# A change to a kernel

A Trainium2 kernel in raw Bass. Each change is traced through the code before it is run; then its result is given, and at the end why.

## The inputs

From the reference program:

~~~python
D_MODEL = 2048
BATCH = 1
SEQ = 256
DEPTH = 1
RMS_EPS = 1e-6
ATTN_HEADS = 16
ATTN_HEAD_DIM = 128
Q_LORA = 512
KV_LORA = 256
IDX_HEADS = 16
IDX_DIM = 64
INDEX_TOPK = 256
Q_BLOCK = 128
SSM_EXPAND = 2
SSM_INNER = SSM_EXPAND * D_MODEL
SSM_HEAD_DIM = 64
SSM_HEADS = SSM_INNER // SSM_HEAD_DIM
SSM_GROUPS = 8
SSM_HEADS_PER_GROUP = SSM_HEADS // SSM_GROUPS
SSM_STATE = 128
SSM_CONV = 4
SSM_CONV_DIM = SSM_INNER + 2 * SSM_GROUPS * SSM_STATE
SSM_CHUNK = 256
PEER_HEADS = 8
PEER_NKEYS = 128
PEER_EXPERTS = PEER_NKEYS * PEER_NKEYS
PEER_KEY_DIM = 128
PEER_TOPK = 16
PEER_BLOCK = 128
IN_WIDTHS = (Q_LORA, KV_LORA, IDX_DIM, IDX_HEADS, SSM_INNER, SSM_CONV_DIM, SSM_HEADS, D_MODEL, D_MODEL)
IN_WIDTH = sum(IN_WIDTHS)
IN_OFFSETS = tuple(int(o) for o in np.cumsum(IN_WIDTHS)[:-1])
kernel_name = "hybrid_dsa_mamba2_peer_block"
_drawn_inputs = setup_inputs
def setup_inputs(seed: int = 0) -> dict:
    key = jax.random.key(seed)
    ks = jax.random.split(key, 26)
    L = DEPTH
    f32 = jnp.float32
    def nrm(k, shape, fan_in):
        return jax.random.normal(k, shape, f32) * (fan_in ** -0.5)
    def gain(k, n):
        return 1.0 + 0.02 * jax.random.normal(k, (L, n), f32)
    dt0 = jnp.exp(jax.random.uniform(ks[13], (L, SSM_HEADS), f32, minval=float(np.log(1e-3)), maxval=float(np.log(1e-1))))
    return {
        "x": jax.random.normal(ks[0], (BATCH, SEQ, D_MODEL), f32),
        "g_norm1": gain(ks[1], D_MODEL),
        "w_in": nrm(ks[2], (L, D_MODEL, IN_WIDTH), D_MODEL),
        "g_cq": gain(ks[3], Q_LORA),
        "g_ckv": gain(ks[4], KV_LORA),
        "w_uq": nrm(ks[5], (L, Q_LORA, ATTN_HEADS * ATTN_HEAD_DIM), Q_LORA),
        "w_ukv": nrm(ks[6], (L, KV_LORA, ATTN_HEADS * 2 * ATTN_HEAD_DIM), KV_LORA),
        "g_qn": gain(ks[7], ATTN_HEAD_DIM),
        "g_kn": gain(ks[8], ATTN_HEAD_DIM),
        "w_iq": nrm(ks[9], (L, Q_LORA, IDX_HEADS * IDX_DIM), Q_LORA),
        "w_o_attn": nrm(ks[10], (L, ATTN_HEADS * ATTN_HEAD_DIM, D_MODEL), ATTN_HEADS * ATTN_HEAD_DIM),
        "conv_w": nrm(ks[11], (L, SSM_CONV, SSM_CONV_DIM), SSM_CONV),
        "conv_b": 0.02 * jax.random.normal(ks[12], (L, SSM_CONV_DIM), f32),
        "dt_bias": dt0 + jnp.log(-jnp.expm1(-dt0)),
        "a_log": jnp.log(jax.random.uniform(ks[14], (L, SSM_HEADS), f32, minval=1.0, maxval=16.0)),
        "d_skip": 1.0 + 0.1 * jax.random.normal(ks[15], (L, SSM_HEADS), f32),
        "g_ssm": gain(ks[16], SSM_INNER),
        "w_o_ssm": nrm(ks[17], (L, SSM_INNER, D_MODEL), SSM_INNER),
        "w_out": nrm(ks[18], (L, D_MODEL, D_MODEL), D_MODEL),
        "g_norm2": gain(ks[19], D_MODEL),
        "w_peer_q": nrm(ks[20], (L, D_MODEL, PEER_HEADS * 2 * PEER_KEY_DIM), D_MODEL),
        "peer_keys": nrm(ks[21], (L, PEER_HEADS, 2, PEER_NKEYS, PEER_KEY_DIM), PEER_KEY_DIM),
        "peer_u": nrm(ks[22], (L, PEER_EXPERTS, D_MODEL), D_MODEL),
        "peer_v": nrm(ks[23], (L, PEER_EXPERTS, D_MODEL), PEER_HEADS),
    }
def setup_inputs(seed=0):
    import zlib
    import numpy as np
    out = dict(_drawn_inputs(seed))
    spreads = {}
    factors = {'g_cq': 3.142,
     'g_ckv': 5.605,
     'g_qn': 6.281,
     'g_kn': 7.519,
     'g_ssm': 16.726,
     'conv_b': 3.958,
     'g_norm2': 7.468}
    for name, (base, spread) in spreads.items():
        noise = np.random.default_rng([zlib.crc32(name.encode()), seed]).standard_normal(out[name].shape)
        drawn = base * np.exp(spread * noise) if base else spread * noise
        out[name] = __import__('jax').numpy.asarray(drawn.astype(out[name].dtype))
    for name, factor in factors.items():
        out[name] = (out[name] * factor).astype(out[name].dtype)
    return out
~~~

## The kernel

This version passes the check below. Parts that the changes do not touch are left out, as marked.

~~~python
from contextlib import ExitStack
import concourse.bass as bass
from concourse import mybir
ALU = mybir.AluOpType
ACT = mybir.ActivationFunctionType
# ... lines 6 to 11 stand in the diff
BANK = 512
PIECE_KC = 2
RING = 4
AHEAD = RING - 1
# ... lines 16 to 21 stand in the diff
EPS = 1e-6
RSQRT_MAGIC = float(0x5F3759DF)
class Steps:
    def __init__(self, eng, sem):
        self.eng, self.sem, self.n, self.offset = eng, sem, 0, 0
    def mark(self, instruction):
        instruction.then_inc(self.sem, 1)
        self.n += 1
        return self.n
    def wait(self, n=None):
        self.eng.wait_ge(self.sem, self.offset + (self.n if n is None else n))
    def wait_apart(self, passed):
        self.wait()
        self.eng.sem_inc(passed, 1)
    def enter(self, index, per_trip, first=0):
        self.n -= first * per_trip
        self.start, self.per = self.n, per_trip
        self.offset, self.first = index * per_trip, first
# ... lines 40 to 42 left out
def hybrid_block(nc, x, g_norm1, w_in, g_cq, g_ckv, w_uq, w_ukv, g_qn, g_kn, w_iq, w_o_attn,
                 conv_w, conv_b, dt_bias, a_log, d_skip, g_ssm, w_o_ssm, w_out,
                 g_norm2, w_peer_q, peer_keys, peer_u, peer_v, out):
    T, D = x.shape[1], x.shape[2]
    NT = T // P
    KC = D // P
# ... lines 49 to 54 left out
    SH = dt_bias.shape[1]
    INNER = g_ssm.shape[1]
    SG = 8
    GH = SH // SG
    SHD = INNER // SH
# ... lines 60 to 62 left out
    TAPS = conv_w.shape[1]
    PH = peer_keys.shape[1]
    NK = peer_keys.shape[3]
    PK = 16
# ... lines 67 to 87 left out
    n_all = n_pq + 4 * KP
    assert all(n % RING == 0 for n in (n_idx, n_attn, J_P, n_ya, n_ssm, G_P, n_wout, n_pq, n_all))
    IN2 = KVL + IDXD + IDXH + SH
    def width_of(at):
        return BANK if at.per or at.k >= n_idx else (QL, IN2)[(at.k - n_first) // KP]
# ... lines 93 to 99 stand in the diff
        top[0] += (size + 31) // 32 * 32
# ... lines 101 to 115 stand in the diff
    rq_i = sb("rq_i", [P, 16], I32)
# ... lines 117 to 122 stand in the diff
    act_hi = sb("act_hi", [P, KC, T], F32R)
    act_lo = sb("act_lo", [P, KC, T], F32R)
    w_raw = sb("w_raw", [P, RING, PIECE_KC, BANK])
# ... lines 126 to 128 left out
    r_bc = top[0]
    bc_t = sb("bc_t", [P, 2 * SG, T])
    r_after_bc = top[0]
# ... lines 132 to 156 left out
    top[0] = r_qi
# ... lines 158 to 160 left out
    top[0] = r_attn_end
# ... lines 162 to 164 left out
    top[0] = r_after_bc
# ... lines 166 to 170 left out
    top[0] = r_attn_end
    ckvn = sb("ckvn", [P, NT, KVL])
    kidx2 = sb("kidx2", [P, NT, 2, IDXD])
    sp = sb("sp", [P, 8, NT * SH])
    x_junk2 = sb("x_junk2", [P, D])
    qi_lo = sb("qi_lo", [P, IDXH * IDXD // P, T], F32R)
    top[0] = r_after_bc
# ... lines 178 to 180 left out
    r_after_y = top[0]
# ... lines 182 to 195 left out
    UNITS = NT * PH
    top[0] = r_after_y
    x1 = sb("x1", [P, NT, D])
    r_keys = top[0]
    keys = sb("keys", [P, 2 * PH, P])
    top[0] = r_keys
    h2 = sb("h2", [P, NT, D])
    keys_t = sb("keys_t", [P, 2 * PH, NK])
    r_late = top[0]
    top[0] = r_bc
    gain2 = sb("gain2", [P, D])
    sq2 = sb("sq2", [P, NT, BANK])
    top[0] -= 4 * NT * BANK
    qp = sb("qp", [P, 2, 4, T])
# ... lines 210 to 215 stand in the diff
    top_f = sb("top_f", [P, 2, PK])
    cand = sb("cand", [P, PK, PK])
    pair_i = sb("pair_i", [P, PK], U32)
# ... lines 219 to 244 stand in the diff
        acc = [ctx.enter_context(nc.psum_tensor(f"acc{i}", [P, 2, BANK], F32)) for i in "AB"]
        A, B = acc
        small = ctx.enter_context(nc.psum_tensor("small", [P, 2, BANK], F32))
        pair_d = ctx.enter_context(nc.psum_tensor("pair_d", [P, 2, BANK], F32))
# ... lines 249 to 251 left out
        w_used = sem("w_used")
        acc_free_act = sem("acc_free_act")
        acc_free_dve = sem("acc_free_dve")
        small_full = sem("small_full")
# ... lines 256 to 302 left out
        h2_ready = sem("h2_ready")
        unit_ids = sem("unit_ids")
        top_ready = sem("top_ready")
        gate_exp = sem("gate_exp")
        u_landed = [sem(f"u_landed{i}") for i in range(U_RING)]
        v_landed = [sem(f"v_landed{i}") for i in range(V_RING)]
        u_free = sem("u_free")
        v_free = sem("v_free")
        v_ids = sem("v_ids")
# ... lines 312 to 318 stand in the diff
        U_first = 9
        U_idx = U_first + 4
# ... lines 321 to 326 left out
        G_U, G_ACT, G_DVE = 12, 10, 2
        sf_act_g, sf_dve_g = sf_act_j + J * J_ACT, sf_dve_j + J * J_DVE
        U_late = U_ssm + SG * G_U
# ... lines 330 to 336 left out
        af_dve_l, af_act_l = af_dve_g + 5 * SG, af_act_g + 2 * SG
        N_CONSTS = 7
        CQ_AT = (4, 5)
        FIRST_TOP = KP
        TOP_TICKS = 3
# ... lines 342 to 347 stand in the diff
                    + sum(m % RING == k % RING and m <= k for m in gates))
        class At:
# ... lines 350 to 372 left out
        def _(sp):
# ... lines 374 to 424 left out
                        piece(n + 3 * KP + 2 * d + k, 2 * d + k, w_o_ssm, g * BANK + k * PIECE_KC * P, d * BANK)
            for base, w in ((n_wout, w_out), (n_pq, w_peer_q)):
# ... lines 427 to 436 stand in the diff
            def select(t, pattern, base, channel, fill):
                steps.wait()
                return pool.affine_select(out=t, in_=t, pattern=pattern, compare_op=ALU.is_ge, fill=fill,
                                          base=base, channel_multiplier=channel)
            steps.mark(pool.memset(ident[:, :], 0.0))
            steps.mark(pool.memset(tri[:, :], 1.0))
            steps.mark(pool.memset(ones[:, :], 1.0))
# ... lines 444 to 450 stand in the diff
            steps.mark(select(tri[:, :], [[1, P]], 0, -1, 0.0))
            for t in range(NT):
                steps.mark(select(causal[:, t, :], [[-1, T]], t * P, 1, -FAR))
# ... lines 454 to 460 stand in the diff
                pool.tensor_copy(cum_rhs0[:, i, :], t[:, :]).then_inc(consts, 1)
            for i in range(2):
# ... lines 463 to 466 left out
            with pool.Fori(0, J) as j:
                pool.wait_ge(acc_free_dve, j * J_AD + af_dve_j)
                pool.tensor_copy(conv_g[:, :, :], taps[:, :, bass.ds(j * 4 + XC, 4)]).then_inc(conv_g_ready, 1)
# ... lines 470 to 473 left out
            steps.wait()
# ... lines 475 to 496 left out
            for d in range(4):
                cols = slice(d * BANK, (d + 1) * BANK)
                pool.wait_ge(acc_free_dve, af_dve_l - 4 + d + 1)
                steps.mark(pool.tensor_tensor(yb[:, :, cols], yb[:, :, cols], gate_b[:, :, cols], ALU.mult))
                steps.wait()
                pool.tensor_tensor(ya[:, :, cols], ya[:, :, cols], yb[:, :, cols], ALU.add).then_inc(mixed, 1)
            pool.wait_ge(small_free_dve, sf_dve_l)
            pool.wait_ge(acc_free_dve, af_dve_l)
            for t in range(NT):
                pool.dma_start(x1[:, t, :], x[0, t * P:(t + 1) * P, :]).then_inc(late_landed[0], 16)
            pool.dma_start(keys[:, :, :], peer_keys[0].rearrange("h c k d -> k (h c) d")).then_inc(late_landed[1], 16)
            pool.dma_start(gain2[:, :], g_norm2[0:1, :].broadcast_to([P, D])).then_inc(late_landed[2], 16)
            def gather_u(u, k):
                n = PK * u + k
                if n >= U_RING:
# ... lines 512 to 518 stand in the diff
                if n >= V_RING:
# ... lines 520 to 526 stand in the diff
                pool.wait_ge(unit_ids, u + 1)
                for k in range(PK):
                    gather_u(u, k)
            pool.wait_ge(w_used, n_all)
            pool.wait_ge(h2_ready, NT)
            pool.wait_ge(small_full, U_late + 20 + 4 * NT)
            for u in range(UNITS):
                if u + LEAD < UNITS:
                    pool.wait_ge(unit_ids, u + LEAD + 1)
                pool.wait_ge(v_ids, u + 1)
                for k in range(PK):
                    if u + LEAD < UNITS:
                        gather_u(u + LEAD, k)
                    gather_v(u, k)
        @block.scalar
        def _(act):
            def split(at):
                slot = at.k % RING
                act.wait_ge(raw_landed[slot], at.landed())
                if at.per or at.k >= RING:
                    act.wait_ge(w_used, at.count(1 - RING))
                w = width_of(at)
                act.activation(w_hi[:, slot, :, 0:w], w_raw[:, slot, :, 0:w], ACT.Copy).then_inc(hi_split, 1)
# ... lines 550 to 552 left out
            def full(u):
                act.wait_ge(small_full, u + 1)
            def turn_hi(u, bank, dst, gain, first):
                full(u)
                for i in range(2):
                    ins = act.activation(dst[:, first + i, :], small[:, bank, i * T:(i + 1) * T], ACT.Copy,
                                         scale=1.0 if gain is None else gain[:, first + i:first + i + 1])
# ... lines 560 to 750 left out
            for n in range(4 * KP):
# ... lines 752 to 755 left out
                if b == 1 and k < 2:
                    for r in (2 * k, 2 * k + 1):
                        full(U_late + 8 + r)
                        act.activation(keys_t[:, 4 * r:4 * r + 4, :].rearrange("p c k -> p (c k)"),
                                       small[:, r % 2, :], ACT.Copy).then_inc(small_free_act, 1)
                if b and k in X1_AT:
# ... lines 762 to 768 stand in the diff
                for g in range(4):
                    for i in range(4):
                        ins = act.activation(v_eid[i * GROUP:(i + 1) * GROUP, u, :, g],
                                             eid[g * GROUP:(g + 1) * GROUP, u, 4 * i:4 * i + 4], ACT.Copy)
                ins.then_inc(v_ids, 1)
            def query_scores(b):
                for t in range(NT):
                    full(U_late + 20 + NT * b + t)
                    act.activation(sc[t][:, 4 * b:4 * b + 4, :].rearrange("p c k -> p (c k)"),
                                   small[:, t, :], ACT.Copy, scale=rstd[:, t:t + 1]).then_inc(small_free_act, 1)
            for n in range(4 * KP):
# ... lines 780 to 789 left out
                if k == KP - 1:
                    done(act, At(n_pq + n))
                    act.activation(qp[:, b % 2].rearrange("p c t -> p (c t)"),
                                   (A if b % 2 == 0 else B)[:, :, :].rearrange("p b n -> p (b n)"),
                                   ACT.Copy).then_inc(acc_free_act, 1)
            query_scores(3)
# ... lines 796 to 807 stand in the diff
            def split(at):
                slot = at.k % RING
# ... lines 810 to 816 left out
            def step(instruction):
                steps.mark(instruction)
                steps.wait()
# ... lines 820 to 1088 left out
            for n in range(4 * KP):
# ... lines 1090 to 1095 left out
                if k == KP - 1:
# ... lines 1097 to 1100 left out
                    dve.tensor_tensor(x1[:, :, cols], x1[:, :, cols], (A, B)[b % 2][:, :, :],
                                      ALU.add).then_inc(acc_free_dve, 1)
            def top_experts(u, between):
                t, h = u // PH, u % PH
                def wait():
                    steps.wait_apart(dve_passed)
                flat = cand[:, :, :].rearrange("p i j -> p (i j)")
                def best16(vals, idxs, tables):
                    for k in range(2):
                        e = slice(8 * k, 8 * k + 8)
                        for v, tb in zip(vals, tables):
                            steps.mark(dve.max(v[:, e], tb))
                        wait()
                        for v, ix, tb in zip(vals, idxs, tables):
                            steps.mark(dve.max_index(ix[:, e], v[:, e], tb))
                            if k == 0:
# ... lines 1117 to 1124 stand in the diff
                steps.mark(dve.tensor_copy(top_f[:, :, :], top_i[:, :, :]))
# ... lines 1126 to 1133 stand in the diff
                steps.wait()
                step(dve.tensor_copy(pair_f[:, :, :], pair_hl[:, :, :]))
# ... lines 1136 to 1165 stand in the diff
                for g in range(4):
                    tokens = slice(g * GROUP, (g + 1) * GROUP)
                    for i in range(4):
# ... lines 1169 to 1182 stand in the diff
                    ticked[0] += 1
            ticked = [0]
# ... lines 1185 to 1208 left out
            dotted = [4]
# ... lines 1210 to 1216 left out
            dotted = [12]
            def two_more():
                some_dots(0, dotted[0], 2)
                dotted[0] += 2
# ... lines 1221 to 1241 stand in the diff
                slot = at.k % RING
                pe.wait_ge(lo_split, at.count(1))
# ... lines 1244 to 1266 left out
            def transpose_to(out, in_, n=P):
                return pe.transpose(out, in_, ident[0:n, 0:n])
# ... lines 1269 to 1514 left out
            for n in range(4 * KP):
# ... lines 1516 to 1523 left out
                if k == 0 and b >= 2:
                    pe.wait_ge(acc_free_act, af_act_l + b - 1)
                piece(At(n_pq + n), BANK, (A, B)[b % 2], q_act_hi, q_act_lo, PIECE_KC * k, k == 0, k == KP - 1, True)
                if n < 2:
                    turn_x1(6 + n)
                if k == SCORES_AT and b:
# ... lines 1530 to 1539 stand in the diff
                    for c in range(4):
                        ps = ((A, B), (small, pair_d))[t][c // 2]
# ... lines 1542 to 1549 stand in the diff
_OUTS = [((1, 256, 2048), "float32")]
def kernel(**inputs):
    import numpy as _np
# ... lines 1553 to 1557 left out
    for name in _INS:
        a = _np.ascontiguousarray(inputs[name])
        arrays[f"in_{name}_dram"] = a
        args.append(nc.dram_tensor(f"in_{name}_dram", a.shape, _mybir.dt.from_np(a.dtype), kind="ExternalInput").ap())
    for i, (shape, dtype) in enumerate(_OUTS):
        dt = _mybir.dt.from_np(_np.dtype(dtype))
        args.append(nc.dram_tensor(f"out_{i}_dram", shape, dt, kind="ExternalOutput").ap())
# ... lines 1565 to 1568 left out
~~~

## The check

Each version is built for the chip and then run in the instruction-level simulator with its race detector on. The run must end, and the outputs must be finite and agree with the reference within bounds. A version can fail by a data race, a semaphore race, a deadlock, NaN or inf, wrong values, a read of memory that it has not written, or a refusal by the build. The simulator fills memory that was never written with NaN and refuses most reads of bytes that still belong to an earlier tile. The race detector takes semaphore waits and drains, with what follows from them, as order. Queue order serves between TensorE's matmuls and transposes, except in the row-tile case below; on another engine it does not order a compute instruction's write after an earlier compute instruction's read, whatever the distance. It also counts as data races, when nothing orders them, two engines on one PSUM bank and 32-partition quadrant, reads included; two matmuls from different row tiles of one tiling mode into one bank and quadrant; and two Pool instructions in which different Q7 cores both read or both write the same 16 partitions, the cores being counted from each operand's start partition. A wait on an engine's compute instruction covers its earlier compute instructions. Most reads of SBUF or PSUM bytes last written under another tensor's name are refused, padding included.

## Change 1, to the kernel above

~~~diff
--- before.py
+++ after.py
@@ -6,6 +6,7 @@
 AX = mybir.AxisListType
 F32 = mybir.dt.float32
 F32R = mybir.dt.float32r
+U8 = mybir.dt.uint8
 I32 = mybir.dt.int32
 U32 = mybir.dt.uint32
 P = 128
@@ -16,6 +17,8 @@
 U_RING = 4
 V_RING = 8
 GROUP = 32
+DENSE = 32
+LOT = 16
 NEG = -1.0e30
 FAR = 3.0e38
 TAKEN = -3.4e38
@@ -93,7 +96,7 @@
     top = [(nc.sbuf_base + 63) // 64 * 64]
     most = [0]
     def sb(name, shape, dtype=F32):
-        size = 4
+        size = 1 if dtype == U8 else 4
         for s in shape[1:]:
             size *= s
         t = nc.alloc_sbuf_tensor_at(name, shape, dtype, offset=top[0])
@@ -101,15 +104,17 @@
         most[0] = max(most[0], top[0])
         return t
     ident = sb("ident", [P, P])
+    r_ident_end = top[0]
     ident_r = sb("ident_r", [P, P], F32R)
     cum_rhs0 = sb("cum_rhs0", [P, 3, P], F32R)
     cum_rhs1 = sb("cum_rhs1", [P, 2, P], F32R)
     future_r = sb("future_r", [P, P], F32R)
     tri = sb("tri", [P, P])
     ones = sb("ones", [P, P])
-    iota16 = sb("iota16", [P, PK])
-    iota_i = sb("iota_i", [P, PK], I32)
+    r_consts = top[0]
+    iota = sb("iota", [P, P])
     COLS = 5 * CC + KC + XC + (QL + KVL) // P + 2 + KC
+    r_columns = top[0]
     columns = sb("columns", [P, COLS])
     steps_bc = sb("steps_bc", [P, 3, SH])
     rq_v = sb("rq_v", [P, 16])
@@ -117,6 +122,8 @@
     rq_a = sb("rq_a", [P, 16])
     ss = sb("ss", [P, 16])
     rstd = sb("rstd", [P, 16])
+    iota_i = sb("iota_i", [P, P], I32)
+    top[0] -= 4 * P
     per_head = sb("per_head", [P, 5, SH])
     da_split = sb("da_split", [P, 4, SH], F32R)
     r_act = top[0]
@@ -210,6 +217,7 @@
     top[0] = r_after_bc
     q_act_hi = sb("q_act_hi", [P, KC, T], F32R)
     q_act_lo = sb("q_act_lo", [P, KC, T], F32R)
+    r_sc_first = top[0]
     sc_first = sb("sc_first", [P, 2 * PH, NK])
     top_v = sb("top_v", [P, 2, PK])
     top_i = sb("top_i", [P, 2, PK], U32)
@@ -219,26 +227,57 @@
     pair_hl = sb("pair_hl", [P, 2, PK], U32)
     pair_f = sb("pair_f", [P, 2, PK])
     pick = sb("pick", [P, PK, PK])
-    part = sb("part", [P, 2, PK])
-    pair_v = sb("pair_v", [P, UNITS, PK])
+    pair_v = sb("pair_v", [P, 8, PK])
     g_max = sb("g_max", [P, UNITS])
     g_sum = sb("g_sum", [P, UNITS])
     g_inv = sb("g_inv", [P, 1])
+    first = sb("first", [P, UNITS, PK])
     eid = sb("eid", [P, UNITS, PK], U32)
+    v_eid = sb("v_eid", [P, UNITS, PK // 4, 4], U32)
     gate = sb("gate", [P, UNITS, PK])
-    dots = sb("dots", [P, UNITS, PK])
-    gelu = sb("gelu", [P, UNITS, PK])
-    assert top[0] <= r_after_y
+    dots = sb("dots", [P, 2, PK])
+    gelu = sb("gelu", [P, 2, PK])
+    share = sb("share", [P, 2, PK])
+    assert top[0] <= r_after_y, top[0] - r_after_y
     top[0] = r_late
+    r_sc_last = top[0]
     sc = [sc_first, sb("sc_last", [P, 2 * PH, NK])]
-    v_eid = sb("v_eid", [P, UNITS, PK // 4, 4], U32)
+    second = sb("second", [P, UNITS, PK])
     weight = sb("weight", [P, 2, PK // 4, 4, GROUP])
-    share = sb("share", [P, UNITS, PK])
+    top[0] = r_ident_end
+    one_first = sb("one_first", [P, 2, LOT, DENSE])
+    assert top[0] <= r_consts
+    top[0] = r_columns
+    picks_t = sb("picks_t", [P, 3, T])
+    gm = sb("gm", [P, UNITS, PK])
+    assert top[0] <= r_act
     top[0] = r_act
     u_slots = sb("u_slots", [P, U_RING, D])
     v_slots = sb("v_slots", [P, V_RING, D])
     assert U_RING * D * 4 <= 2 * KC * T * 4
-    assert top[0] <= r_after_bc and most[0] <= nc.sbuf_usable_end, most[0]
+    assert top[0] <= r_after_bc
+    top[0] = r_after_bc
+    h2_t = sb("h2_t", [P, KC, T])
+    ud = sb("ud", [P, 2, D])
+    top[0] = r_keys + 4 * NT * D
+    ut = sb("ut", [P, 2, 4, P])
+    junk = [None, sb("junk1", [P, 2, D], U8)]
+    top[0] = r_bc
+    junk[0] = sb("junk0", [P, 2, D], U8)
+    dense = []
+    for i, at_byte in enumerate((r_after_y, r_keys + 4 * D, r_sc_first, r_sc_last)):
+        top[0] = at_byte
+        dense.append(sb(f"dense{i}", [P, DENSE // 4, T]))
+    top[0] = r_after_bc + 4 * KC * T
+    h2_late = sb("h2_late", [P, D])
+    vd, one_second = [], []
+    for i, at_byte in enumerate((r_after_bc + 4 * D, r_after_bc, r_after_bc + 12 * D, r_after_y + 4 * D)):
+        top[0] = at_byte
+        vd.append(sb(f"vd{i}", [P, D]))
+    for i, at_byte in enumerate((r_after_bc + 12 * D, r_after_bc)):
+        top[0] = at_byte
+        one_second.append(sb(f"one_second{i}", [P, LOT, P]))
+    assert most[0] <= nc.sbuf_usable_end, most[0]
     with ExitStack() as ctx:
         def sem(name):
             return ctx.enter_context(nc.semaphore(name))
@@ -312,7 +351,28 @@
         shared = sem("shared")
         gelued = sem("gelued")
         weighed = sem("weighed")
-        merged = sem("merged")
+        h_full = sem("h_full")
+        h_turned = sem("h_turned")
+        x1_pushed = sem("x1_pushed")
+        ud_landed = [sem(f"ud_landed{i}") for i in range(2)]
+        ut_full = sem("ut_full")
+        ut_done = sem("ut_done")
+        ut_used = sem("ut_used")
+        d_taken = sem("d_taken")
+        hb_full = sem("hb_full")
+        hb_turned = sem("hb_turned")
+        normed = sem("normed")
+        picks_full = sem("picks_full")
+        picks_turned = sem("picks_turned")
+        squares = sem("squares")
+        second_ready = sem("second_ready")
+        first_ready = sem("first_ready")
+        g_full = sem("g_full")
+        g_taken = sem("g_taken")
+        vd_landed = [sem(f"vd_landed{i}") for i in range(4)]
+        vd_free = sem("vd_free")
+        merged_act = sem("merged_act")
+        merged_dve = sem("merged_dve")
         stored = sem("stored")
         U_turn_x = 1
         S0_dve = 1 + 8
@@ -342,6 +402,20 @@
         X1_AT = (4, 5)
         SCORES_AT = 0
         LEAD = 2
+        FIRST_DENSE = NK - DENSE
+        LAST_GATHERED = FIRST_DENSE * NK - 1
+        QUARTERS = 4 * DENSE
+        EARLY_QUARTERS = 28
+        DENSE_UNITS = 5
+        LOTS = T // LOT
+        def top_units(u):
+            return (range(3), range(3, 7), range(7, 11), range(11, 14), range(14, 16))[u] if u < 5 else range(0)
+        def quarters_before(u, q):
+            n = QUARTERS - EARLY_QUARTERS
+            i = 4 * u + q
+            return n * (i + 1) // (4 * DENSE_UNITS) - n * i // (4 * DENSE_UNITS)
+        def halves_before(i):
+            return 2 * DENSE * min(i + 1, 29) // 29 - 2 * DENSE * min(i, 29) // 29
         def gate_loads(trips, k):
             gates = range(2 * KP, 3 * KP)
             return (trips * sum(m % RING == k % RING for m in gates)
@@ -427,10 +501,31 @@
                 with sp.Fori(0, 2) as d:
                     for k in range(2):
                         full_block(d * (2 * KP) + (base + k * KP), k * KP, w, d * (2 * BANK) + k * BANK)
-            for t in range(NT):
-                sp.wait_ge(merged, 2 * (t + 1))
-                sp.dma_start(out[0, t * P:(t + 1) * P, :], x1[:, t, :]).then_inc(stored, 16)
-            sp.wait_ge(stored, 16 * NT)
+            sp.wait_ge(w_used, n_all)
+            for b in range(DENSE):
+                if b >= 2:
+                    sp.wait_ge(ut_full, 4 * (b - 1))
+                sp.dma_start(ud[:, b % 2, :], peer_u[0, (FIRST_DENSE + b) * NK:(FIRST_DENSE + b + 1) * NK, :]
+                             ).then_inc(ud_landed[b % 2], 16)
+            for b in range(DENSE):
+                if b == 0:
+                    sp.wait_ge(hb_full, 4)
+                elif b == 1:
+                    sp.wait_ge(g_full, LOTS)
+                elif b == 3:
+                    sp.wait_ge(x1_pushed, NT)
+                elif b >= 4:
+                    sp.wait_ge(vd_free, b - 3)
+                sp.dma_start(vd[b % 4][:, :], peer_v[0, (FIRST_DENSE + b) * NK:(FIRST_DENSE + b + 1) * NK, :]
+                             ).then_inc(vd_landed[b % 4], 16)
+            sp.wait_ge(merged_act, 4)
+            sp.dma_start(out[0, 0:P, :], h2[:, 0, :]).then_inc(stored, 16)
+            for i in range(2):
+                cols = slice(i * 2 * BANK, (i + 1) * 2 * BANK)
+                sp.wait_ge(merged_act, 4 + i + 1)
+                sp.wait_ge(merged_dve, i + 1)
+                sp.dma_start(out[0, P:2 * P, cols], u_slots[:, 0, cols]).then_inc(stored, 16)
+            sp.wait_ge(stored, 16 * 3)
         @block.gpsimd
         def _(pool):
             steps = Steps(pool, pool_step)
@@ -444,7 +539,7 @@
             steps.mark(pool.memset(causal[:, :, :], FAR))
             steps.mark(pool.memset(keep_c[:, :], 0.0))
             steps.mark(pool.memset(keep[:, 0:P], 0.0))
-            steps.mark(pool.iota(iota_i[:, :], pattern=[[1, PK]], base=0, channel_multiplier=0))
+            steps.mark(pool.iota(iota_i[:, :], pattern=[[1, P]], base=0, channel_multiplier=0))
             steps.wait()
             steps.mark(pool.affine_select(out=ident[:, :], in_=ident[:, :], compare_op=ALU.not_equal, fill=1.0,
                                           base=0, pattern=[[-1, P]], channel_multiplier=1))
@@ -454,7 +549,7 @@
             steps.mark(select(keep_c[:, 0:P], [[-1, P]], 0, 1, NEG))
             steps.mark(select(keep_c[:, P:3 * P], [[-1, T]], P, 1, NEG))
             steps.mark(select(keep[:, 0:P], [[1, P]], 0, -1, NEG))
-            steps.mark(pool.tensor_copy(iota16[:, :], iota_i[:, :]))
+            steps.mark(pool.tensor_copy(iota[:, :], iota_i[:, :]))
             steps.wait()
             pool.tensor_copy(ident_r[:, :], ident[:, :]).then_inc(consts, 1)
             for i, t in enumerate((tri, ones, ones)):
@@ -512,7 +607,8 @@
                     pool.wait_ge(u_free, n - U_RING + 1)
                     pool.sem_inc(pool_passed, 1)
                 pool.indirect_dma_start(u_slots[:, n % U_RING, :], None, peer_u[0],
-                                        bass.IndirectOffsetOnAxis(ap=eid[:, u, k:k + 1], axis=0)
+                                        bass.IndirectOffsetOnAxis(ap=eid[:, u, k:k + 1], axis=0),
+                                        bounds_check=LAST_GATHERED if n >= U_RING else NK * NK - 1, oob_is_err=False
                                         ).then_inc(u_landed[n % U_RING], 16)
             def gather_v(u, m):
                 n = PK * u + m
@@ -520,7 +616,8 @@
                     pool.wait_ge(v_free, (n - V_RING) // 4 + 1)
                     pool.sem_inc(pool_passed, 1)
                 pool.indirect_dma_start(v_slots[:, n % V_RING, :], None, peer_v[0],
-                                        bass.IndirectOffsetOnAxis(ap=v_eid[:, u, m // 4, m % 4:m % 4 + 1], axis=0)
+                                        bass.IndirectOffsetOnAxis(ap=v_eid[:, u, m // 4, m % 4:m % 4 + 1], axis=0),
+                                        bounds_check=LAST_GATHERED if n >= V_RING else NK * NK - 1, oob_is_err=False
                                         ).then_inc(v_landed[n % V_RING], 16)
             pool.wait_ge(w_used, n_pq)
             for u in range(LEAD):
@@ -762,7 +859,7 @@
                     x1_turn(2 * (b - 1) + X1_AT.index(k))
             def unit_softmax(u):
                 act.wait_ge(top_ready, u + 1)
-                act.activation(gate[:, u, :], pair_v[:, u, :], ACT.Exp, bias=g_max[:, u:u + 1],
+                act.activation(gate[:, u, :], pair_v[:, u % 8, :], ACT.Exp, bias=g_max[:, u:u + 1],
                                accum_out=g_sum[:, u:u + 1]).then_inc(gate_exp, 1)
             def spread_ids(u):
                 act.wait_ge(unit_ids, u + 1)
@@ -796,12 +893,85 @@
             spread_ids(0)
             unit_softmax(1)
             spread_ids(1)
-            for u in range(UNITS):
-                if u + LEAD < UNITS:
-                    unit_softmax(u + LEAD)
-                    spread_ids(u + LEAD)
+            for r in range(8):
+                act.wait_ge(h_full, r + 1)
+                act.activation(h2_t[:, 4 * (r % 4):4 * (r % 4) + 4, r // 4 * P:(r // 4 + 1) * P],
+                               small[:, r % 2, :].rearrange("p (c t) -> p c t", c=4), ACT.Copy).then_inc(h_turned, 1)
+            def take_quarter(i):
+                act.wait_ge(ut_full, i + 1)
+                if i >= 2:
+                    act.wait_ge(ut_used, i - 1)
+                act.activation(ut[:, i % 2, :, :].rearrange("p c e -> p (c e)"), small[:, i % 2, :],
+                               ACT.Copy).then_inc(ut_done, 1)
+            def take_block(b):
+                act.wait_ge(ut_used, 4 * (b + 1))
+                if b == 0:
+                    act.wait_ge(x1_pushed, 1)
+                if b == 2 * (DENSE // 4):
+                    act.wait_ge(unit_ids, PH)
+                if b == 3 * (DENSE // 4):
+                    act.wait_ge(unit_ids, UNITS)
+                act.activation(dense[b // (DENSE // 4)][:, b % (DENSE // 4), :],
+                               pair_d[:, 0, b % 2 * T:(b % 2 + 1) * T], ACT.Gelu).then_inc(d_taken, 1)
+            taken = [0]
+            def take_quarters(n):
+                for i in range(taken[0], taken[0] + n):
+                    if i + 1 < QUARTERS:
+                        take_quarter(i + 1)
+                    if i % 4 == 3:
+                        take_block(i // 4)
+                taken[0] += n
+            def unit_gelu(u):
                 act.wait_ge(u_free, PK * (u + 1))
-                act.activation(gelu[:, u, :], dots[:, u, :], ACT.Gelu).then_inc(gelued, 1)
+                act.activation(gelu[:, u % 2, :], dots[:, u % 2, :], ACT.Gelu).then_inc(gelued, 1)
+                for v in top_units(u):
+                    if v >= 2:
+                        unit_softmax(v)
+                        spread_ids(v)
+            def second_keys(j):
+                if j >= 2:
+                    act.wait_ge(g_full, j - 1)
+                for i in range(LOT):
+                    ins = act.activation(one_second[j % 2][:, i, :], iota[:, :], ACT.Square,
+                                         bias=picks_t[:, 2, j * LOT + i:j * LOT + i + 1])
+                ins.then_inc(squares, 1)
+                act.wait_ge(squares, j + 1)
+                act.activation(one_second[j % 2][:, :, :], one_second[j % 2][:, :, :], ACT.Relu, scale=-1.0,
+                               bias=iota[:, 1:2]).then_inc(second_ready, 1)
+            take_quarter(0)
+            take_quarters(EARLY_QUARTERS)
+            unit_gelu(0)
+            for u in range(PH):
+                if u == DENSE_UNITS:
+                    for r in range(4):
+                        act.wait_ge(hb_full, r + 1)
+                        act.activation(h2_late[:, r * BANK:(r + 1) * BANK], pair_d[:, r % 2, :],
+                                       ACT.Copy).then_inc(hb_turned, 1)
+                    for t in range(NT):
+                        act.wait_ge(picks_full, t + 1)
+                        act.activation(picks_t[:, 0:2, t * P:(t + 1) * P],
+                                       pair_d[:, t, 0:2 * P].rearrange("p (c t) -> p c t", c=2), ACT.Copy)
+                        act.activation(picks_t[:, 2, t * P:(t + 1) * P], pair_d[:, t, 2 * P:3 * P], ACT.Copy,
+                                       scale=-1.0).then_inc(picks_turned, 1)
+                    act.wait_ge(picks_turned, NT)
+                for q in range(4):
+                    if u < DENSE_UNITS:
+                        take_quarters(quarters_before(u, q))
+                    elif u < DENSE_UNITS + 2:
+                        for j in range(2):
+                            second_keys(8 * (u - DENSE_UNITS) + 2 * q + j)
+                    if q == 3:
+                        unit_gelu(u + 1)
+            for u in range(PH + 1, UNITS):
+                unit_gelu(u)
+            act.wait_ge(vd_free, DENSE)
+            for c in range(4):
+                act.activation(h2[:, 0, c * BANK:(c + 1) * BANK], (A, B)[c // 2][:, c % 2, :],
+                               ACT.Copy).then_inc(merged_act, 1)
+            act.wait_ge(v_free, 4 * UNITS)
+            for c in (0, 2):
+                act.activation(u_slots[:, 0, c * BANK:(c + 1) * BANK], (small, pair_d)[c // 2][:, 0, :],
+                               ACT.Copy).then_inc(merged_act, 1)
         @block.vector
         def _(dve):
             steps = Steps(dve, dve_step)
@@ -1117,8 +1287,6 @@
                                 steps.mark(dve.match_replace(tb, v[:, e], tb, TAKEN))
                         wait()
                 dve.wait_ge(small_free_act, sf_act_l + 4 + NT * (h // 2) + t + 1)
-                steps.mark(dve.tensor_copy(part[:, 0, :], iota16[:, :]))
-                wait()
                 best16([top_v[:, c, :] for c in range(2)], [top_i[:, c, :] for c in range(2)],
                        [sc[t][:, 2 * h + c, :] for c in range(2)])
                 between()
@@ -1126,8 +1294,8 @@
                 steps.mark(dve.tensor_tensor(cand[:, :, :], top_v[:, 0, :].unsqueeze(2).broadcast_to([P, PK, PK]),
                                              top_v[:, 1, :].unsqueeze(1).broadcast_to([P, PK, PK]), ALU.add))
                 wait()
-                best16([pair_v[:, u, :]], [pair_i], [flat])
-                dve.tensor_scalar(g_max[:, u:u + 1], pair_v[:, u, 0:1], -1.0, None, ALU.mult).then_inc(top_ready, 1)
+                best16([pair_v[:, u % 8, :]], [pair_i], [flat])
+                dve.tensor_scalar(g_max[:, u:u + 1], pair_v[:, u % 8, 0:1], -1.0, None, ALU.mult).then_inc(top_ready, 1)
                 between()
                 steps.mark(dve.tensor_scalar(pair_hl[:, 0, :], pair_i[:, :], 4, None, ALU.logical_shift_right))
                 steps.mark(dve.tensor_scalar(pair_hl[:, 1, :], pair_i[:, :], PK - 1, None, ALU.bitwise_and))
@@ -1136,30 +1304,41 @@
                 picks = (pick, cand)
                 for c in range(2):
                     steps.mark(dve.tensor_tensor(picks[c][:, :, :], pair_f[:, c, :].unsqueeze(2).broadcast_to([P, PK, PK]),
-                                                 iota16[:, :].unsqueeze(1).broadcast_to([P, PK, PK]), ALU.is_equal))
+                                                 iota[:, 0:PK].unsqueeze(1).broadcast_to([P, PK, PK]), ALU.is_equal))
                 steps.wait()
                 for c in range(2):
                     steps.mark(dve.tensor_tensor(picks[c][:, :, :], picks[c][:, :, :],
                                                  top_f[:, c, :].unsqueeze(1).broadcast_to([P, PK, PK]), ALU.mult))
                 steps.wait()
                 for c in range(2):
-                    steps.mark(dve.tensor_reduce(part[:, c, :], picks[c][:, :, :], AX.X, ALU.add))
+                    steps.mark(dve.tensor_reduce((first, second)[c][:, u, :], picks[c][:, :, :], AX.X, ALU.add))
                 steps.wait()
-                dve.scalar_tensor_tensor(eid[:, u, :], part[:, 0, :], float(NK), part[:, 1, :], ALU.mult,
+                dve.scalar_tensor_tensor(eid[:, u, :], first[:, u, :], float(NK), second[:, u, :], ALU.mult,
                                          ALU.add).then_inc(unit_ids, 1)
             def some_dots(u, first, n):
                 for k in range(first, first + n):
                     i = PK * u + k
                     dve.wait_ge(u_landed[i % U_RING], (i // U_RING + 1) * 16)
+                    if i >= 2:
+                        dve.wait_ge(u_free, i - 1)
+                    if i == PK:
+                        dve.wait_ge(small_full, U_late + 20 + 4 * NT)
+                    if i == PK * PH:
+                        dve.wait_ge(hb_turned, 4)
                     slot = u_slots[:, i % U_RING, :]
-                    dve.tensor_tensor_reduce(slot, slot, h2[:, u // PH, :], 1.0, 0.0, ALU.mult, ALU.add,
-                                             dots[:, u, k:k + 1]).then_inc(u_free, 1)
-            def weights_of(u):
+                    dve.tensor_tensor_reduce(junk[min(u, 1)][:, i % 2, :], slot,
+                                             h2[:, 0, :] if u < PH else h2_late[:, :], 1.0, 0.0, ALU.mult, ALU.add,
+                                             dots[:, u % 2, k:k + 1]).then_inc(u_free, 1)
+            def norm_gate(u):
                 dve.wait_ge(gate_exp, u + 1)
                 step(dve.reciprocal(g_inv[:, 0:1], g_sum[:, u:u + 1]))
+                step(dve.tensor_scalar(gate[:, u, :], gate[:, u, :], g_inv[:, 0:1], None, ALU.mult))
+                dve.scalar_tensor_tensor(gm[:, u, :], first[:, u, :], float(FIRST_DENSE), gate[:, u, :], ALU.is_lt,
+                                         ALU.mult).then_inc(normed, 1)
+            def weights_of(u):
+                dve.wait_ge(normed, u + 1)
                 dve.wait_ge(gelued, u + 1)
-                dve.scalar_tensor_tensor(share[:, u, :], gelu[:, u, :], g_inv[:, 0:1], gate[:, u, :], ALU.mult,
-                                         ALU.mult).then_inc(shared, 1)
+                dve.tensor_tensor(share[:, u % 2, :], gelu[:, u % 2, :], gm[:, u, :], ALU.mult).then_inc(shared, 1)
                 dve.wait_ge(shared, u + 1)
                 if u >= 2:
                     dve.wait_ge(v_free, 4 * (u - 1))
@@ -1169,14 +1348,25 @@
                         ins = dve.tensor_tensor(
                             weight[i * GROUP:(i + 1) * GROUP, u % 2, :, g, :],
                             ident[tokens, tokens].unsqueeze(1).broadcast_to([GROUP, 4, GROUP]),
-                            share[tokens, u, 4 * i:4 * i + 4].unsqueeze(2).broadcast_to([GROUP, 4, GROUP]), ALU.mult)
+                            share[tokens, u % 2, 4 * i:4 * i + 4].unsqueeze(2).broadcast_to([GROUP, 4, GROUP]), ALU.mult)
                 ins.then_inc(weighed, 1)
-            def merge(t):
-                dve.wait_ge(v_free, 4 * PH * (t + 1))
-                for i, ps in enumerate(((A, B), (small, pair_d))[t]):
-                    cols = x1[:, t, i * 2 * BANK:(i + 1) * 2 * BANK]
-                    dve.tensor_tensor(cols, cols, ps[:, :, :].rearrange("p b n -> p (b n)"),
-                                      ALU.add).then_inc(merged, 1)
+            def first_keys(j):
+                lot = slice(j * LOT, (j + 1) * LOT)
+                o = one_first[:, j % 2, :, :]
+                if j >= 2:
+                    dve.wait_ge(g_full, j - 1)
+                step(dve.tensor_tensor(o, iota[:, FIRST_DENSE:NK].unsqueeze(1).broadcast_to([P, LOT, DENSE]),
+                                       picks_t[:, 0, lot].unsqueeze(2).broadcast_to([P, LOT, DENSE]), ALU.is_equal))
+                dve.tensor_tensor(o, o, picks_t[:, 1, lot].unsqueeze(2).broadcast_to([P, LOT, DENSE]),
+                                  ALU.mult).then_inc(first_ready, 1)
+            def gate_lot(j):
+                dve.wait_ge(g_full, j + 1)
+                gates = small[:, j % 2, :].rearrange("p (t b) -> p b t", b=DENSE)
+                n = DENSE // 4
+                for i in range(4):
+                    o = dense[i][:, :, j * LOT:(j + 1) * LOT]
+                    ins = dve.tensor_tensor(o, o, gates[:, i * n:(i + 1) * n, :], ALU.mult)
+                ins.then_inc(g_taken, 1)
             def next_tick():
                 if ticked[0] < 4 * KP:
                     tick(At(n_pq + ticked[0]))
@@ -1221,21 +1411,39 @@
             top_experts(2, two_more)
             for u in range(1, UNITS):
                 some_dots(u, 0, 4)
+                for v in top_units(u - 1):
+                    norm_gate(v)
                 weights_of(u - 1)
                 dotted = [4]
-                def four_dots():
-                    some_dots(u, dotted[0], 4)
-                    dotted[0] += 4
-                if u + LEAD < UNITS:
-                    top_experts(u + LEAD, four_dots)
-                else:
-                    four_dots()
-                    four_dots()
-                some_dots(u, 12, 4)
-                if u == PH + LEAD:
-                    merge(0)
+                def dots_to(n):
+                    some_dots(u, dotted[0], n - dotted[0])
+                    dotted[0] = n
+                calls = 2 * len(top_units(u))
+                called = [0]
+                def between():
+                    called[0] += 1
+                    dots_to(4 + 12 * called[0] // calls)
+                for v in top_units(u):
+                    top_experts(v, between)
+                if u == DENSE_UNITS + 1:
+                    dve.wait_ge(picks_turned, NT)
+                    first_keys(0)
+                    first_keys(1)
+                if 0 <= u - DENSE_UNITS - 1 < 2:
+                    for i in range(8):
+                        j = 8 * (u - DENSE_UNITS - 1) + i
+                        dots_to(4 + 12 * (i + 1) // 8)
+                        if j == 0:
+                            dve.wait_ge(d_taken, DENSE)
+                        gate_lot(j)
+                        if j + 2 < LOTS:
+                            first_keys(j + 2)
+                dots_to(PK)
             weights_of(UNITS - 1)
-            merge(1)
+            dve.wait_ge(v_free, 4 * UNITS)
+            for c in (1, 3):
+                dve.tensor_copy(u_slots[:, 0, c * BANK:(c + 1) * BANK], (small, pair_d)[c // 2][:, 1, :]
+                                ).then_inc(merged_dve, 1)
         @block.tensor
         def _(pe):
             def piece(at, width, acc_out, hi, lo, kc, first, last, channels):
@@ -1530,10 +1738,100 @@
                     key_scores(b - 1)
             key_scores(3)
             pe.wait_ge(small_free_act, sf_act_l + 4 + 4 * NT)
+            pe.wait_ge(h2_ready, NT)
+            for r in range(8):
+                if r >= 2:
+                    pe.wait_ge(h_turned, r - 1)
+                for c in range(4):
+                    k = 4 * (r % 4) + c
+                    ins = transpose_to(small[:, r % 2, c * P:(c + 1) * P], h2[:, r // 4, k * P:(k + 1) * P])
+                ins.then_inc(h_full, 1)
+            def push_x1(t, banks):
+                for c in range(4):
+                    ins = pe.matmul(banks[c // 2][:, c % 2, :], ident[:, :], x1[:, t, c * BANK:(c + 1) * BANK],
+                                    start=True, stop=False)
+                ins.then_inc(x1_pushed, 1)
+            pe.wait_ge(acc_free_act, af_act_l + 4)
+            push_x1(0, (A, B))
+            pe.wait_ge(h_turned, 8)
+            def turn_quarter(i):
+                b, q = i // 4, i % 4
+                pe.wait_ge(ud_landed[b % 2], (b // 2 + 1) * 16)
+                if i >= 2:
+                    pe.wait_ge(ut_done, i - 1)
+                for c in range(4):
+                    k = 4 * q + c
+                    ins = transpose_to(small[:, i % 2, c * P:(c + 1) * P], ud[:, b % 2, k * P:(k + 1) * P])
+                ins.then_inc(ut_full, 1)
+            quartered = [0]
+            def dense_quarters(n):
+                for i in range(quartered[0], quartered[0] + n):
+                    b, q = i // 4, i % 4
+                    if i + 1 < QUARTERS:
+                        turn_quarter(i + 1)
+                    pe.wait_ge(ut_done, i + 1)
+                    if q == 0 and b >= 2:
+                        pe.wait_ge(d_taken, b - 1)
+                    for c in range(4):
+                        ins = pe.matmul(pair_d[:, 0, b % 2 * T:(b % 2 + 1) * T], ut[:, i % 2, c, :], h2_t[:, 4 * q + c, :],
+                                        start=q == 0 and c == 0, stop=q == 3 and c == 3)
+                    ins.then_inc(ut_used, 1)
+                quartered[0] += n
+            def turn_late():
+                pe.wait_ge(d_taken, DENSE)
+                for r in range(4):
+                    if r >= 2:
+                        pe.wait_ge(hb_turned, r - 1)
+                    for c in range(4):
+                        ins = transpose_to(pair_d[:, r % 2, c * P:(c + 1) * P], h2_t[:, 4 * r + c, P:2 * P])
+                    ins.then_inc(hb_full, 1)
+                pe.wait_ge(normed, UNITS)
+                for t in range(NT):
+                    pe.wait_ge(hb_turned, t + 3)
+                    for c, of in enumerate((first, gate, second)):
+                        ins = transpose_to(pair_d[:, t, c * P:(c + 1) * P],
+                                           of[:, t * PH:(t + 1) * PH, :].rearrange("p u k -> p (u k)"))
+                    ins.then_inc(picks_full, 1)
+            def scatter_gates(j):
+                pe.wait_ge(second_ready, j + 1)
+                pe.wait_ge(first_ready, j + 1)
+                if j >= 2:
+                    pe.wait_ge(g_taken, j - 1)
+                for i in range(LOT):
+                    ins = pe.matmul(small[:, j % 2, i * DENSE:(i + 1) * DENSE], one_second[j % 2][:, i, :],
+                                    one_first[:, j % 2, i, :], start=True, stop=True)
+                ins.then_inc(g_full, 1)
+            halved = [0]
+            def dense_halves(n):
+                for i in range(halved[0], halved[0] + n):
+                    b, t = i // 2, i % 2
+                    if t == 0:
+                        pe.wait_ge(vd_landed[b % 4], (b // 4 + 1) * 16)
+                    for c in range(4):
+                        ins = pe.matmul(((A, B), (small, pair_d))[t][c // 2][:, c % 2, :],
+                                        dense[b // (DENSE // 4)][:, b % (DENSE // 4), t * P:(t + 1) * P],
+                                        vd[b % 4][:, c * BANK:(c + 1) * BANK], start=False, stop=t == 0 and b == DENSE - 1)
+                    if t == 1:
+                        ins.then_inc(vd_free, 1)
+                halved[0] += n
+            turn_quarter(0)
+            dense_quarters(EARLY_QUARTERS)
             for u in range(UNITS):
                 t, h = u // PH, u % PH
-                pe.wait_ge(weighed, u + 1)
+                if u == DENSE_UNITS:
+                    turn_late()
+                if u == PH:
+                    pe.wait_ge(g_taken, LOTS)
+                    pe.wait_ge(picks_turned, NT)
+                    push_x1(1, (small, pair_d))
                 for q in range(4):
+                    if u < DENSE_UNITS:
+                        dense_quarters(quarters_before(u, q))
+                    elif u < DENSE_UNITS + 2:
+                        for j in range(2):
+                            scatter_gates(8 * (u - DENSE_UNITS) + 2 * q + j)
+                    if q == 0:
+                        pe.wait_ge(weighed, u + 1)
                     n = PK * u + 4 * q
                     for g in range(4):
                         pe.wait_ge(v_landed[(n + g) % V_RING], ((n + g) // V_RING + 1) * 16)
@@ -1542,8 +1840,10 @@
                         for g in range(4):
                             ins = pe.matmul(ps[g * GROUP:(g + 1) * GROUP, c % 2, :], weight[:, u % 2, q, g, :],
                                             v_slots[:, (n + g) % V_RING, c * BANK:(c + 1) * BANK],
-                                            start=h == 0 and q == 0, stop=h == PH - 1 and q == 3)
+                                            start=False, stop=u == UNITS - 1 and q == 3)
                     ins.then_inc(v_free, 1)
+                    if t == 1:
+                        dense_halves(halves_before(4 * h + q))
 _INS = ["x", "g_norm1", "w_in", "g_cq", "g_ckv", "w_uq", "w_ukv", "g_qn", "g_kn", "w_iq", "w_o_attn",
         "conv_w", "conv_b", "dt_bias", "a_log", "d_skip", "g_ssm", "w_o_ssm", "w_out",
         "g_norm2", "w_peer_q", "peer_keys", "peer_u", "peer_v"]
~~~

### Trace

1. Hunks in order.
- U8, DENSE=32 and LOT=16 are added, and `sb` sizes U8 at 1 byte.
- `iota16` becomes `iota` [P,128]. `iota_i` shares bytes with `per_head`.
- `r_sc_first` is marked. `part` goes, `pair_v` becomes a ring of 8, and `dots`, `gelu`, `share` become rings of 2. `first`, `second`, `gm` are kept for all units.
- New overlays: `one_first`, `picks_t`, `gm`, `h2_t`, `ud`, `ut`, `junk`, `dense0..3`, `h2_late`, `vd0..3`, `one_second`.
- New semaphores replace `merged`. Schedule helpers are added.
- SP loads `ud` and `vd` blocks and stores three outputs.
- Pool: wider iota, and bounds on the gathers.
- ACT: h2 turns, `take_quarter`, `take_block`, `second_keys`, final copies.
- DVE: junk outputs, `norm_gate`, `first_keys`, `gate_lot`, final copies.
- PE: h2 transposes, `push_x1`, `dense_quarters`, `turn_late`, `scatter_gates`, `dense_halves`.

2. Constants. `one_first` is 2*16*32*4 = 4096 bytes over 4608 bytes of old constants, so it ends before `ones`. `picks_t` (3072) plus `gm` (1024) is 4096 bytes. It covers `rstd`, whose last printed ACT reads are in `query_scores(3)`. Those increment `small_free_act`, PE waits for it, and ACT later waits on `h_full` and `picks_full`, so the overwrite is ordered. The `iota_i`/`per_head` overlap depends on the writers of `per_head`, which are left out; nothing is concluded from it.

3. `h2_t` covers `q_act_hi` and `ud` covers `q_act_lo` (16384 bytes each). ACT writes `h2_t` after `h_full`, which PE posts after its last query matmul. SP writes `ud` after `w_used` reaches n_all. `ut` takes the first 4096 bytes of `keys_t`, `junk1` the next 4096. Does `junk1` overwrite live keys? At i == PK DVE waits `small_full` for `U_late + 20 + 4 * NT`, after all score matmuls.

4. `dense0` lies over x1[:,0], `dense1` over h2[:,1], `dense2` over `sc_first`, `dense3` over `sc_last`. ACT waits `x1_pushed` 1 at b=0, `unit_ids` 8 at b=16 and 16 at b=24. h2[:,1] was last read by the PE transposes behind `h_full`. Later dots use `h2_late`.

5. Can the `unit_ids` waits deadlock? Block 16 ends with quarter 67, in ACT's u=1, q=3 call (28+5*8=68). DVE reaches unit 7's ids in its loop u=2. It needs `gelued` 2 and `gate_exp` 7 first; both come from `unit_gelu(1)`, which ACT issued in u=0. Block 24 ends with quarter 99, in ACT's u=3, q=2 call. DVE's u=4 needs `gelued` 4 and `gate_exp` 14, both from `unit_gelu(3)` in ACT's u=2. Unit 4's dots need `gather_u(4, 15)`, hence `v_free` 10, which PE reaches at u=2, q=1. No cycle appears.

6. `pair_v[:, u % 8, :]`: units 8..10 overwrite slots 0..2 in DVE's u=2, after `norm_gate(0..2)` waited `gate_exp` in u=1. Units 14 and 15 overwrite 6 and 7 in u=4; these were normed in u=2 and u=3. The ring is safe.

7. Gathers. An id above 12287 leaves the slot unchanged. The first 4 U and first 8 V gathers use the full bound, so stale slots hold finite rows. `gm` is zero for first >= 96, so a skipped expert contributes 0. The dense path supplies it: Square(iota - second), then Relu(1 - s), gives the one-hot, and `one_first` carries the gate.

8. Quarter handshake, `small`. `small[:, i % 2, :]` is one 2 KiB bank per parity. PE writes bank i%2 after `ut_done` i-1, so quarter i-2 has left that bank. This one is bank-separated.

9. Does `pair_d` have the same separation? PE writes `pair_d[:, 0, b % 2 * T:(b % 2 + 1) * T]`. With T=256 fp32, the halves are columns 0..255 and 256..511 of the single bank 0. PE waits `d_taken` b-1 only for b >= 2, meaning blocks 0..b-2 were taken. Block b-1's read is not covered by that wait.

10. First trips. ACT runs `take_quarter(0)`; then i=0 takes quarter 1, i=1 takes 2, i=2 takes 3. At i=3 it takes quarter 4, bringing `ut_done` to 5, and then `take_block(0)` waits `ut_used` 4 and reads `pair_d[:, 0, 0:256]`. PE at i=3 turned quarter 4 before its four matmuls, and `ut_used` becomes 4. PE at i=4 (b=1, q=0): `turn_quarter(5)` waits `ut_done` 4, then the matmul waits `ut_done` 5. There is no `d_taken` wait because b < 2. It writes `pair_d[:, 0, 256:512]` with start.

11. Could `ut_done` 5 imply the block read finished? It is posted by `take_quarter(4)`, which ACT issues before `take_block(0)`. A wait on an instruction covers earlier ones only. `ud_landed` comes from SP after `ut_full`, which PE posts, and says nothing of ACT's read. The reverse direction fails too: `take_block(0)` waits `ut_used` 4 and i=4 posts 5. So ACT's read and PE's write meet on bank 0, all quadrants, unordered.

12. Middle trip, b=10: ACT's `take_block(9)` follows `take_quarter(40)`, which gives `ut_done` 41. PE's i=40 waits `ut_done` 41 and `d_taken` 9 (blocks 0..8). Block 9's read is again open. The last case is b=31 against `take_block(30)`, likewise. The Trainium skill's PSUM page says a different address in the same bank and quadrant still collides. Disjoint halves therefore do not help.

13. Late places. `turn_late` waits `d_taken` 32 and alternates banks with `hb_turned`; the picks wait `hb_turned` 3 and 4. `scatter_gates` alternates `small` banks behind `g_taken`. `push_x1(1, ...)` waits `g_taken` 16 and `picks_turned` 2. vd3 waits `x1_pushed` 2 before landing on x1[:,1]. The final ACT copies use bank 0 and the DVE copies bank 1 of `small` and `pair_d`. These hold.

14. Legality. U8 junk goes to SBUF, PSUM writes by PE are fp32, and each matmul output stays in one bank. Printed `start` and `stop` flags are consistent: x1 starts each bank and everything after accumulates. Nothing printed points to a build refusal.

15. Weighing. The values and the waits around the rings look sound. The `pair_d` bank 0 conflict is met first at block 1, well before any output, and no wait orders it on any schedule. The forecast is a data race between the TensorE matmul of block b and the ScalarE Gelu read of block b-1.

Verdict before the run: it fails with a data race (chance of passing: 6 in 100).

### Result

The version failed with a data race.

~~~text
PsumBankConflict: PSUM bank conflict (core 0): Activation READ(pair_d) and the earlier PE WRITE(pair_d) both use PSUM bank 6, partitions 0-31, and nothing orders them: the earlier instruction is PE instruction #7863 and engine Activation is only synchronized with PE instructions through #7855.
Prior Instruction I-12962 :  PE Matmult out=[dt.float32@pair_d_set+256:[[1024, 128], [1, 256]]] in=[dt.float32@h2_t_161_set+768:[[4096, 128], [1, 256]], dt.float32@ut_163_set+384:[[1024, 128], [1, 128]]] start_tensor_calc=False stop_tensor_calc=False tile_size=(128, 128) tile_position=(0, 0)  update:S[ut_used]++1
Current Instruction I-5016 : ACT Activation wait:S[x1_pushed]>=1 out=[dt.float32@dense0_166_set:[[2048, 128], [1, 256]]] in=[dt.float32@pair_d_set:[[1024, 128], [1, 256]], 0, 1, 0] func=ActivationFunctionType.Gelu  update:S[d_taken]++1
~~~

## Trying a fix

Trace steps 9 to 12 found this fault. PE Matmult I-12962 (#7863) writes `pair_d` at +256, and Activation I-5016 reads `pair_d` at +0 for `dense0`, both in bank 6; Activation is synchronized with PE only through #7855. Blocks need separate banks, which makes the existing `d_taken` wait sufficient.

~~~diff
--- before.py
+++ after.py
@@ -913,5 +913,5 @@
                     act.wait_ge(unit_ids, UNITS)
                 act.activation(dense[b // (DENSE // 4)][:, b % (DENSE // 4), :],
-                               pair_d[:, 0, b % 2 * T:(b % 2 + 1) * T], ACT.Gelu).then_inc(d_taken, 1)
+                               pair_d[:, b % 2, 0:T], ACT.Gelu).then_inc(d_taken, 1)
             taken = [0]
             def take_quarters(n):
@@ -1774,5 +1774,5 @@
                         pe.wait_ge(d_taken, b - 1)
                     for c in range(4):
-                        ins = pe.matmul(pair_d[:, 0, b % 2 * T:(b % 2 + 1) * T], ut[:, i % 2, c, :], h2_t[:, 4 * q + c, :],
+                        ins = pe.matmul(pair_d[:, b % 2, 0:T], ut[:, i % 2, c, :], h2_t[:, 4 * q + c, :],
                                         start=q == 0 and c == 0, stop=q == 3 and c == 3)
                     ins.then_inc(ut_used, 1)
~~~

Adjacent blocks now use different banks, and block b reuses its bank only after `d_taken` reaches b-1, which covers block b-2. Until `turn_late`, the printed unit matmuls write A and B, so bank 1 of `pair_d` looks free; no space or count changes. An earlier reader of bank 1 in left-out lines is a small risk. The larger one is a second fault in the later gate and dense phases, which the run had not reached. Chance of passing: 77 in 100.

The patched version deadlocked.

~~~text
DeadlockException: Deadlock detected!
simulate(): machine quiescent with 17 timeline(s) still parked — deadlock:
  core 0 I-1082: parked on SemWait { wait: SyncWait { sync_type: semaphore, id: 187, ant_name: Some("ut_full"), wait_mode: sem_ge_imm, wait_value: Some(48), wait_reg: None }, receive_overhead_ns: 0 }
  core 0 I-13433: parked on SemWait { wait: SyncWait { sync_type: semaphore, id: 168, ant_name: Some("v_landed0"), wait_mode: sem_ge_imm, wait_value: Some(32), wait_reg: None }, receive_overhead_ns: 12 }
  core 0 I-1574: parked on SemWait { wait: SyncWait { sync_type: semaphore, id: 176, ant_name: Some("u_free"), wait_mode: sem_ge_imm, wait_value: Some(37), wait_reg: None }, receive_overhead_ns: 8 }
[cut]
~~~

### A second try, on top of the first

The bank conflict is gone; a cycle it hid shows. PE waits `v_landed0` 32, row 8 of unit 0. Pool issues `gather_u(2, 8)` before `gather_v(0, 8)` and waits `u_free` 37, dot 4 of unit 2. DVE reaches it after `weights_of(1)`, which needs `unit_gelu(1)`; ACT issues that after quarter batch q=3, whose transposes PE has not reached. Only 44 quarters are turned, so SP waits at 48. The message is cut; ACT's and DVE's waits are inferred. Issuing a unit's v rows before its u rows breaks this for every unit. The same slip stands in DVE loops 6 and 7: V rows of units 5 and 6 need 12 dots of the next unit, which the lots hold back until PE scatters further. Those dots must precede the lots.

~~~diff
--- before.py
+++ after.py
@@ -633,7 +633,8 @@
                 pool.wait_ge(v_ids, u + 1)
                 for k in range(PK):
-                    if u + LEAD < UNITS:
+                    gather_v(u, k)
+                if u + LEAD < UNITS:
+                    for k in range(PK):
                         gather_u(u + LEAD, k)
-                    gather_v(u, k)
         @block.scalar
         def _(act):
@@ -1426,4 +1427,5 @@
                 for v in top_units(u):
                     top_experts(v, between)
+                dots_to(PK)
                 if u == DENSE_UNITS + 1:
                     dve.wait_ge(picks_turned, NT)
@@ -1433,5 +1435,4 @@
                     for i in range(8):
                         j = 8 * (u - DENSE_UNITS - 1) + i
-                        dots_to(4 + 12 * (i + 1) // 8)
                         if j == 0:
                             dve.wait_ge(d_taken, DENSE)
@@ -1439,5 +1440,4 @@
                         if j + 2 < LOTS:
                             first_keys(j + 2)
-                dots_to(PK)
             weights_of(UNITS - 1)
             dve.wait_ge(v_free, 4 * UNITS)
~~~

V rows of unit u now need only dots of unit u+1, up to the twelfth. Those need `unit_gelu(u)`, which ACT has already issued. Loop 6 can wait `picks_turned` while PE finishes unit 4, and PE's scatters then meet the lots without waiting for later dots. All gather counts per ring are unchanged. Phases from `turn_late` on are still unexercised, so an overlay race, a flag fault or a value error there is the main remaining risk. Chance of passing: 69 in 100.

The patched version passed the check.

The run confirms separate banks together with the new gather order and dots placed before the lots; it was not run on a chip. Both faults are cured. The patch gives up interleaving u with v gathers and dots with lots. Try 2's "before its u rows" means those of unit u + LEAD. No run tested the loop 6 and 7 hunks apart from the gather hunk, so they are not proven singly. No further place shows.

## Why change 1 failed

Two rules decide the case. By the first message and the Trainium skill's PSUM page, order is needed per bank and quadrant, not per column. Before the change, the printed unit matmuls of the second token half filled `pair_d`, and `merge(1)` read it only after its `v_free` wait.

The second rule is that an in-order queue holds every item behind all the waits that stand before it, so a fetch issued LEAD units ahead makes the current unit's rows depend on later dots. That order was harmless before: in the printed unit loop ACT's `unit_softmax`, `spread_ids` and `Gelu` waited on DVE, not on PE. The change put quarter batches that need PE in front of `unit_gelu`, and lots that need PE's scatters between the dots.

A chip would be exposed too: the PSUM page reports TensorE writes against ScalarE reads of one bank and quadrant raising `PSUM_COLLISION` and wrong reads when they overlap, disjoint columns included. This kernel's overlap on a chip is not run.

The trace in hindsight. Steps 9, 10 and 12 decided the first fault, and the result confirms the pair that they name.

Step 5 is false in "No cycle appears". `unit_gelu(1)` does stand in ACT's u=0, as the step says, but ACT reaches it only after the q=3 quarters of that unit, while PE stands at q=2 for a v row. The step followed the dots of unit 4 through `v_free` and did not follow v rows back through the u gathers that precede them. The second run met this cycle. Step 15 is false for the same reason where it says that "the waits around the rings look sound".

Step 11 is false in "`ud_landed` comes from SP after `ut_full`" for the trip it examines: SP waits on `ut_full` only `if b >= 2`, and block 1's load follows just `w_used` at n_all. The conclusion stands, since neither wait covers ACT's read.

Step 2 left `per_head` open and used only printed `rstd` reads; step 3's `U_late` count rests partly on left-out lines. The patched version keeps the overlays, rings and late handshakes of steps 3, 4, 6 and 13, which raised no complaint there.

To carry over. When two halves of a PSUM tensor serve as a double buffer between two engines, compute the bank of each half in bytes. If both fall in one bank and share a quadrant, check for a wait that covers the previous block's read, not only the one two blocks back. For deadlock, place every engine at its first blocked instruction and follow each queue's earlier items too, prefetches included.
